# Trunk of grouped-query attention, squared-ReLU MLPs and a gated depthwise convolution

A Trainium2 kernel in Tile, and a series of changes to it. Each change is traced through the code, then its result is given.

The kernel keeps activations feature-major in eight 128-row tiles and forms most large products on TensorE from high and low `F32R` parts, three matmuls per product in `passes`. Weights stream through the `raw` buffers and are split ahead of use. The remaining modulation vectors are computed in 80 small units, which `mod_run` places among the attention and MLP work on VectorE. Attention runs 96 steps (16 heads by 6 key tiles) with the order of TensorE, ScalarE and VectorE fixed by `tc.manual_schedule`; where no order is fixed, the scheduler orders ready work. Semaphores follow from the tracked reads and writes of each tile, and a tagged tile waits for a released slot of its tag before its first write.

## The inputs

The reference program's inputs, by name, type and shape:

~~~text
x: float32 [1, 512, 1024]
c: float32 [1, 1024]
ctx: float32 [1, 256, 1024]
c_ctx: float32 [1024]
norm1_g: float32 [2, 1024]
norm2_g: float32 [2, 1024]
mod_w: float32 [2, 1024, 6144]
mod_b: float32 [2, 6144]
mlp_up: float32 [2, 1024, 4096]
mlp_down: float32 [2, 4096, 1024]
gqa_w_qkv: float32 [1, 1024, 1536]
gqa_q_g: float32 [1, 64]
gqa_k_g: float32 [1, 64]
gqa_w_o: float32 [1, 1024, 1024]
conv_w_pw1: float32 [1, 1024, 2048]
conv_b_pw1: float32 [1, 2048]
conv_w_dw: float32 [1, 31, 1024]
conv_b_dw: float32 [1, 1024]
conv_ln_g: float32 [1, 1024]
conv_ln_b: float32 [1, 1024]
conv_w_pw2: float32 [1, 1024, 1024]
conv_b_pw2: float32 [1, 1024]
diff_w_qkv: float32 [0, 1024, 3072]
diff_q_g: float32 [0, 64]
diff_k_g: float32 [0, 64]
diff_lam_q1: float32 [0, 64]
diff_lam_k1: float32 [0, 64]
diff_lam_q2: float32 [0, 64]
diff_lam_k2: float32 [0, 64]
diff_subln_g: float32 [0, 128]
diff_w_o: float32 [0, 1024, 1024]
swa_w_qkv: float32 [0, 1024, 1536]
swa_q_g: float32 [0, 64]
swa_k_g: float32 [0, 64]
swa_sink: float32 [0, 16]
swa_w_o: float32 [0, 1024, 1024]
~~~

## The kernel

This version passes the check below. Parts that the changes do not touch are left out, as marked.

~~~python
from contextlib import ExitStack
import numpy as np
import concourse.bass as bass
import concourse.tile as tile
from concourse import mybir
from concourse._compat import with_exitstack
F32 = mybir.dt.float32
F32R = mybir.dt.float32r
AF = mybir.ActivationFunctionType
ALU = mybir.AluOpType
AX = mybir.AxisListType
PSUM = bass.MemoryType.PSUM
P = 128
D = 1024
NT = D // P
SEQ = 512
CTX = 256
DFF = 4096
HD = 64
NH = 16
NKV = 4
NKEY = CTX + SEQ
NKT = NKEY // P
TAPS = 31
PAD = TAPS // 2
EPS = 1e-6
NPH = 4
NGRP = D * NPH // P
NBLK = 7
SHUF = 2
OFFJ = 6
LASTD = 3
KVCUT = [2, 3, 4]
NU = 16
KP = (0, 3)
QP = (1, 0)
RM = ((1, 1), (1, 1))
SPLIT = (3,)
POOLW = (43, 44)
WOT = ((4, 4, 0), (0, 0, 0))
FULL = [t for t in range(NKT) if t not in SPLIT]
B0 = 1
NCONV = (8, 4)
STOP = False
START = [
# ... lines 46 to 310 left out
SHORT = (0, 1, 2, 4)
def taps_of(blocks):
    return [(NPH * sh + d + PAD, d, sh) for sh in range(-4, 5) for d in range(1 - NPH, NPH)
            if sh + 4 in blocks and 0 <= NPH * sh + d + PAD < TAPS]
ENDS = taps_of([0, 8])
ALL_ENDS = ENDS + taps_of([B0])
PAR = [("cc", 16), ("sel", 2), ("mask", 2), ("mask2", 2), ("b01", 16), ("modb", 96), ("n1g", 16), ("n2g", 16), ("bpw1", 16), ("bdw", 8), ("lng", 8), ("lnb", 8), ("bpw2", 8), ("wend", NT * len(ALL_ENDS))]
POFF = {}
# ... lines 319 to 322 left out
NPAR = _o
HS = [slice(0, 256), slice(256, 512)]
CST = [("ident", P), ("cos", 4 * 32), ("sin", 4 * 32), ("qg", HD), ("kg", HD), ("i32", 32)]
COFF = {}
# ... lines 327 to 330 left out
NCST = _o
@with_exitstack
def trunk(ctx: ExitStack, tc: tile.TileContext, par, cst, xT, cT, modp, modt, wqkv, wo, up, down, pw1, wtoe, pw2, out):
    nc = tc.nc
    pers = ctx.enter_context(tc.tile_pool(name="pers", bufs=1))
    wraw = ctx.enter_context(tc.tile_pool(name="wraw", bufs=2))
    whl = ctx.enter_context(tc.tile_pool(name="whl", bufs=4))
    sm = ctx.enter_context(tc.tile_pool(name="sm", bufs=4))
    tp = ctx.enter_context(tc.tile_pool(name="tp", bufs=1))
    def tmp(n=512, dt=F32):
        return tp.tile([P, n], dt, tag="t", name="t", bufs=6)
    ps = ctx.enter_context(tc.tile_pool(name="ps", bufs=1, space=PSUM))
    rr = [0]
    def mm_bank():
        i = rr[0] % 5
        rr[0] += 1
        if i < 3:
            return ps.tile([P, 512], F32, tag="mm", name="mm", bufs=3)
        return ps.tile([P, 512], F32, tag="pv", name="pv", bufs=2)
    def sn_bank():
        return ps.tile([P, 512], F32, tag="sn", name="sn", bufs=3)
    def ms_bank():
        return ps.tile([P, 512], F32, tag="sn", name="sn", bufs=3)
    par_t = pers.tile([P, NPAR], F32, name="par_t")
    nc.sync.dma_start(par_t, par)
    def pcol(name, i=0, n=1):
        o, _ = POFF[name]
        return par_t[:, o + i:o + i + n]
    cst_t = pers.tile([P, NCST], F32, name="cst_t")
    ident = cst_t[:, 0:P]
    sel = pcol("sel", 0, 2)[0:4]
    ones = pers.tile([P, P], F32, name="ones")
    nc.vector.memset(ones, 1.0)
    inv_d = pers.tile([P, P], F32, name="inv_d")
    nc.vector.memset(inv_d, 1.0 / D)
    ident_r = pers.tile([P, P], F32R, name="ident_r")
    def act_set(name):
        tc.keep_in_program_order(nc.scalar.preload_act_table_set(name))
    act_set("natural_log_exp_and_others")
    sil = pers.tile([P, NT, 2], F32, name="sil")
    sil4 = pers.tile([P, NT * 4 + 96], F32R, name="sil4")
    nc.vector.memset(sil4[:, NT * 4:].bitcast(F32), 0.0)
    s4 = sil4[:, 0:NT * 4].rearrange("p (k q) -> p k q", q=4)
    cc = pcol("cc", 0, 16).rearrange("p (k q) -> p k q", q=2)
    nc.scalar.activation(sil, cc, AF.Exp, scale=-1.0)
    nc.vector.tensor_scalar(out=sil, in0=sil, scalar1=1.0, scalar2=None, op0=ALU.add)
    nc.vector.reciprocal(out=sil, in_=sil)
    nc.vector.tensor_tensor(out=sil, in0=sil, in1=cc, op=ALU.mult)
    nc.scalar.copy(s4[:, :, 0:2], sil)
    nc.vector.tensor_tensor(out=s4[:, :, 2:4], in0=sil, in1=s4[:, :, 0:2].bitcast(F32), op=ALU.subtract)
    hh, hl = [], []
    spare = [pers.tile([P, SEQ], F32, tag=f"{n}{j}", name="m2") for j in range(4, NT) for n in ("hh", "hl")]
    extra = [None, ()]
    def split_parts(raw, pos):
# ... lines 385 to 388 left out
        def cast(i):
            hi = pool.tile([P, 1024], F32R, tag="whi", name="whi", bufs=4)
            lo = pool.tile([P, 1024], F32R, tag="wlo", name="wlo", bufs=4)
            nc.scalar.copy(hi, raw[:, i * 1024:(i + 1) * 1024])
            res.append((hi, lo))
        def low(i, eng=nc.gpsimd if pos in POOLW else nc.vector):
            hi, lo = res[i]
            eng.tensor_tensor(out=lo, in0=raw[:, i * 1024:(i + 1) * 1024], in1=hi.bitcast(F32), op=ALU.subtract)
        def part(i, *e):
            cast(i)
            low(i, *e)
        def at(o, n):
            hi, lo = res[o // 1024]
            o %= 1024
            return hi[:, o:o + n], lo[:, o:o + n]
        return lambda *e: part(0, *e), lambda *e: part(1, *e), at, {f"{n}{i}": lambda f=f, i=i: f(i) for n, f in (("C", cast), ("L", low)) for i in range(2)}
    def split_pair(raw):
# ... lines 406 to 409 left out
        def cast(i):
            o, n, names = cuts[i]
            hi = extra[0].tile([P, 1024], F32R, tag="whi", name="whi", bufs=4)
            lo = extra[0].tile([P, 1024], F32R, tag="wlo", name="wlo", bufs=4)
# ... lines 414 to 421 left out
        def add(out, a, b, op=ALU.add):
            nc.vector.tensor_tensor(out=out, in0=a, in1=b, op=op)
# ... lines 424 to 429 left out
    PAIR_ORDER = ("c0", "l0", "a21", "a11", "c1", "l1", "a12", "c2", "l2", "s3", "c3", "l3")
    def split(raw, pos):
        if pos in paired:
            at, steps = split_pair(raw)
# ... lines 434 to 452 left out
    mlp_pos = []
    paired = set()
    def mlp_w(l):
        start = len(wlist)
        ups = []
        for kind, g, *i in mlp_order():
            if kind == "u":
                ups.append(len(wlist))
                if g >= NCONV[l]:
                    paired.add(len(wlist))
                wlist.append(up[l, g])
            else:
                wlist.append(down[l, g, i[0]])
        mlp_pos.append((start, set(ups)))
    mlp_w(0)
    for i in range(8):
        wlist.append(pw1[i])
    for i in range(4):
        wlist.append(pw2[i])
    mlp_w(1)
    wready = []
    wpos = [0]
    def w_load():
        raw = wraw.tile([P, 2048], F32, tag="raw", name="raw")
        nc.sync.dma_start(raw, wlist[wpos[0]])
        wpos[0] += 1
        return raw, wpos[0] - 1
    def w_fetch():
        if wpos[0] < len(wlist):
            wready.append(split(*w_load()))
# ... lines 483 to 492 left out
    def w_next(ahead=1):
        while len(wready) < 1 + ahead and wpos[0] < len(wlist):
            w_fetch()
        return wready.pop(0)
    def w_prefetch(n):
        while len(wready) < n and wpos[0] < len(wlist):
            w_fetch()
    def rsqrt_small(v, n):
        s = sm.tile([P, 8], F32, tag="s1", name="s1")
        nc.scalar.activation(s[:, :n], v, AF.Ln)
        r0 = sm.tile([P, 8], F32, tag="s2", name="s2")
        nc.scalar.activation(r0[:, :n], s[:, :n], AF.Exp, scale=-0.5)
        t = sm.tile([P, 8], F32, tag="s3", name="s3")
        nc.vector.tensor_tensor(out=t[:, :n], in0=r0[:, :n], in1=r0[:, :n], op=ALU.mult)
        nc.vector.scalar_tensor_tensor(out=t[:, :n], in0=t[:, :n], scalar=-0.5, in1=v, op0=ALU.mult, op1=ALU.mult)
        r = sm.tile([P, 8], F32, tag="s4", name="s4")
        nc.vector.scalar_tensor_tensor(out=r[:, :n], in0=t[:, :n], scalar=1.5, in1=r0[:, :n], op0=ALU.add, op1=ALU.mult)
        return r
    def rstd_bcast(sqs, st, rb):
# ... lines 512 to 517 left out
        v = sm.tile([P, 8], F32, tag="s0", name="s0")
# ... lines 519 to 526 left out
    class SqAcc:
        def __init__(self, eng):
            self.t = [None, None]
            self.eng = eng
        def add(self, src, hf):
            s = tmp(256)
            nc.scalar.activation(s, src, AF.Square)
            if self.t[hf] is None:
                self.t[hf] = pers.tile([P, 256], F32, tag="sqa", name="sqa", bufs=4)
                self.eng.tensor_copy(self.t[hf], s)
            else:
                self.eng.tensor_tensor(out=self.t[hf], in0=self.t[hf], in1=s, op=ALU.add)
    def norm_half(sq, hf, A, B, full=None):
        if hf == 0:
            norm_half.sn = [sn_bank(), sn_bank()]
# ... lines 542 to 548 left out
    def pair_gemm(evac, after, ticks=(0, 0, 0)):
        mod_run(ticks[0])
        ws = [w_next(1), w_next(1)]
        accs = [mm_bank() for _ in range(4)]
        for hf in range(2):
            hs = HS[hf]
            for k in range(NT):
                for i in range(4):
                    passes(accs[i][:, hs], *ws[i // 2](k * 256 + i % 2 * P, P), hh[k][:, hs], hl[k][:, hs],
                           k == 0, k == NT - 1)
            if evac is not None:
                for i in range(4):
                    evac(i, hf, accs[i][:, hs])
            mod_run(ticks[1 + hf])
            if after is not None:
                after(hf)
        return accs
# ... lines 566 to 571 left out
    def passes(acc, ahi, alo, bhi, blo, first, last):
        nc.tensor.matmul(acc, lhsT=ahi, rhs=bhi, start=first, stop=False)
        nc.tensor.matmul(acc, lhsT=ahi, rhs=blo, start=False, stop=False)
        nc.tensor.matmul(acc, lhsT=alo, rhs=bhi, start=False, stop=last)
    mcol = pers.tile([P, 12, NT], F32, name="mcol")
    gcol = pers.tile([P, 12, NT], F32, name="gcol")
    modi = {}
    sbc = pers.tile([P, D], F32, name="sbc")
    def mod_slot(l, v):
        return l * 6 + v
    mod_raw = []
    def mod_fetch():
        if len(mod_raw) + mod_pos[0] < len(mod_units):
            idx, b, i = mod_units[mod_pos[0] + len(mod_raw)]
            raw = wraw.tile([P, 1024], F32, tag="mraw", name="mraw", bufs=2)
            nc.sync.dma_start(raw, modt[idx, b, :, i * 1024:(i + 1) * 1024])
            mod_raw.append(raw)
    def mod_unit(raw, idx, b, i):
        l, v = MODV[idx]
        s = mod_slot(l, v)
        nc.vector.scalar_tensor_tensor(
            out=tmp(1024, mybir.dt.bfloat16), in0=raw, scalar=1.0, in1=sbc, op0=ALU.mult, op1=ALU.mult,
            accum_out=mcol[:, s, 2 * b + i:2 * b + i + 1])
        if b == 3 and i == 1:
            mod_final(l, v)
    def mod_final(l, v):
        s = mod_slot(l, v)
        mb = pcol("modb", l * 48 + v * 8, 8)
        nc.vector.tensor_tensor(out=mcol[:, s], in0=mcol[:, s], in1=mb, op=ALU.add)
        if v in (1, 4):
            g = pcol("n1g" if v == 1 else "n2g", l * 8, 8)
            nc.vector.scalar_tensor_tensor(out=gcol[:, s], in0=mcol[:, s], scalar=1.0, in1=g, op0=ALU.add, op1=ALU.mult)
    MODV = [(0, 2), (0, 3), (0, 4), (0, 5)] + [(1, v) for v in range(6)]
    mod_units = [(i, b, h) for i in range(10) for b in range(4) for h in range(2)]
    mod_pos = [0]
    def mod_run(k):
        for _ in range(k):
            if mod_pos[0] < len(mod_units):
                while len(mod_raw) < 2 and len(mod_raw) + mod_pos[0] < len(mod_units):
                    mod_fetch()
                u = mod_units[mod_pos[0]]
                mod_pos[0] += 1
                mod_unit(mod_raw.pop(0), *u)
                mod_fetch()
    def col(l, v, j):
        return mcol[:, mod_slot(l, v), j:j + 1]
    def acol(l, v, j):
        return gcol[:, mod_slot(l, v), j:j + 1]
    def squares_hi(mp, at, key, r):
        ah = mp.tile([P, SEQ], F32R, tag="ah", name="ah", bufs=8)
        al = mp.tile([P, SEQ], F32R, tag="al", name="al", bufs=8)
        nc.scalar.activation(r, r, AF.Square)
        nc.scalar.copy(ah, r)
        at[key] = (ah, al)
        return ah, al
    def squares_lo(al, r, ah):
        nc.vector.tensor_tensor(out=al, in0=r, in1=ah.bitcast(F32), op=ALU.subtract)
    def squares(mp, at, key, r):
        ah, al = squares_hi(mp, at, key, r)
        squares_lo(al, r, ah)
    def relu2(mp, at, key, acc):
        r = tmp()
        nc.scalar.activation(r, acc, AF.Relu)
        squares(mp, at, key, r)
    def quads(mp, full):
        forms = {n: [mp.tile([P, 4, 256], F32R, name=f"{n}{e}") for e in "hl"] for n in ("t2", "t3", "t4")}
        first, second = HS
        def quad(j):
            b = {}
            for i in (j, j + 4):
                hf = slice(0, SEQ) if full is None else first
                b[i] = tmp() if full is None else full[i]
                nc.vector.tensor_tensor(out=b[i][:, hf], in0=hh[i][:, hf].bitcast(F32),
                                        in1=hl[i][:, hf].bitcast(F32), op=ALU.add)
            b11, b12, b21, b22 = (b[i][:, hs] for i in (j, j + 4) for hs in HS)
            pair = [tmp(), tmp()]
            t1, t2, t3, t4 = (t[:, hs] for t in pair for hs in HS)
            nc.vector.tensor_tensor(out=t1, in0=b11, in1=b12, op=ALU.subtract)
            nc.vector.scalar_tensor_tensor(out=t2, in0=t1, scalar=-1.0, in1=b22, op0=ALU.mult, op1=ALU.subtract)
            nc.vector.tensor_tensor(out=t3, in0=b22, in1=b12, op=ALU.subtract)
            nc.vector.scalar_tensor_tensor(out=t4, in0=t2, scalar=-1.0, in1=b21, op0=ALU.mult, op1=ALU.subtract)
            for n, t in (("t2", t2), ("t3", t3), ("t4", t4)):
                hi, lo = (f[:, j] for f in forms[n])
                nc.scalar.copy(hi, t)
                nc.vector.tensor_tensor(out=lo, in0=t, in1=hi.bitcast(F32), op=ALU.subtract)
        def t1_split():
            for j in range(4):
                b, t1 = tmp(), tmp(256)
                nc.vector.tensor_tensor(out=b, in0=hh[j].bitcast(F32), in1=hl[j].bitcast(F32), op=ALU.add)
                nc.vector.tensor_tensor(out=t1, in0=b[:, first], in1=b[:, second], op=ALU.subtract)
                nc.scalar.copy(hh[j][:, second], t1)
                nc.vector.tensor_tensor(out=hl[j][:, second], in0=t1, in1=hh[j][:, second].bitcast(F32), op=ALU.subtract)
        at = {n: [(f[0][:, k], f[1][:, k]) for k in range(4)] for n, f in forms.items()}
        at["b11"] = [(hh[k][:, first], hl[k][:, first]) for k in range(4)]
        at["b21"] = [(hh[k + 4][:, first], hl[k + 4][:, first]) for k in range(4)]
        at["b22"] = [(hh[k + 4][:, second], hl[k + 4][:, second]) for k in range(4)]
        at["t1"] = [(hh[k][:, second], hl[k][:, second]) for k in range(4)]
        return at, quad, t1_split
# ... lines 670 to 675 left out
    def mlp(l, v, after):
        final = after is None
        sq = SqAcc(nc.vector)
        first, second = HS
        with tc.tile_pool(name=f"mlp{l}", bufs=1) as mp:
            at = {}
            start, ups = mlp_pos[l]
            full = None if l == 0 else [mp.tile([P, SEQ], F32, tag="ah" if j % 2 else "al", name="hf", bufs=8) for j in range(NT)]
            extra[0], extra[1] = mp, ups
            proj_residual(l, v, norm_mlp(l, full))
            accs = pair_gemm(None, None)
            if l == 0:
                mod_run(8)
            for i in range(4):
                relu2(mp, at, i, accs[i])
            t, quad, t1_split = quads(mp, full)
            if l:
                for j in range(4):
# ... lines 694 to 708 left out
            dense = [False]
            def d_unit(auto=True):
                g, j = downs.pop(0)
                if j % 4 == 0:
# ... lines 713 to 727 left out
                def down(n=1):
                    for _ in range(min(n, len(downs))):
                        d_unit(False)
                def mod():
                    if l == 0:
                        mod_run(1)
# ... lines 734 to 778 left out
            ET = mybir.EngineType
# ... lines 780 to 830 left out
    with ExitStack() as st0:
        ap = st0.enter_context(tc.tile_pool(name="ap", bufs=1))
# ... lines 833 to 841 left out
        def q4_pair():
            return [ap.tile([P, 1024], F32, tag="q4", name="mraw0", bufs=4) for _ in range(2)]
        mvq = {}
        ab = pers.tile([P, 4, 2, 2, 2], F32, name="ab")
        kv_acc = [mm_bank() for _ in range(3)]
        def pv_bank():
            return ps.tile([P, 512], F32, tag="pv", name="pv", bufs=2)
# ... lines 849 to 854 left out
        eps_t = pers.tile([P, 1], F32, name="eps_t")
        nc.vector.memset(eps_t, EPS)
        sel68 = pers.tile([P, 2], F32R, name="sel68")
        nc.scalar.copy(sel68, pcol("mask2", 0, 2))
        sh4 = pers.tile([P, 4 * 4 + 96], F32R, name="sh4")
# ... lines 860 to 864 left out
        def load_c(i):
            t = ap.tile([P, 2 * CTX], F32, tag="u", name="cx", bufs=NU)
# ... lines 867 to 869 left out
        def load_x(j):
            t = ap.tile([P, SEQ], F32, tag="kk", name="x0", bufs=8)
            nc.sync.dma_start(t, xT[:, j])
            x0.append(t)
        mraw0 = [[None, None] for _ in range(4)]
        raw0 = wraw.tile([P, 2048], F32, tag="raw", name="raw")
        early = [whl.tile([P, 1024], F32, tag=tag, name="m1", bufs=4) for tag in ("whi", "wlo")]
# ... lines 877 to 890 left out
        mraw0[0][1] = mod_load(0, 1, [wraw.tile([P, 1024], F32, tag="mraw", name="mraw", bufs=2) for _ in range(2)])
# ... lines 892 to 895 left out
        rinv = {"c": ap.tile([P, CTX], F32, name="rbc_s"), "x": ap.tile([P, SEQ], F32, tag="vt", name="rbx_s")}
        width = {"c": CTX, "x": SEQ}
        hc = [None] * NT
        rcol = pers.tile([P, 8], F32, name="rcol")
        ecol = pers.tile([P, 8], F32, name="ecol")
        for j in range(NT):
            hh.append(pers.tile([P, SEQ], F32R, tag=f"hh{j}", name=f"hh{j}"))
            hl.append(pers.tile([P, SEQ], F32R, tag=f"hl{j}", name=f"hl{j}"))
        engines = {"V": nc.vector, "P": nc.gpsimd}
        tiles, rows, w_hl, tots, msq, lrow, l_r, srow = {}, {}, {}, {}, {}, {}, {}, {}
        def u_tile(name, dt=F32R):
            return ap.tile([P, 512], dt, tag="u", name=name, bufs=NU)
        def mod_hi(b, v, q):
            tiles[b, v, q] = [u_tile("mhi")]
            nc.scalar.copy(tiles[b, v, q][0], mraw0[b][v][q])
# ... lines 911 to 924 left out
        def mod_row(b, v):
            rows[b, v] = tmp()[0:4, 0:256]
            nc.scalar.copy(rows[b, v], regions[b, v][0:4])
# ... lines 928 to 942 left out
        def source(k, j):
            return cx[j] if k == "c" else x0[j]
        def target(k, j):
            if k == "x":
                return hh[j], hl[j]
            if hc[j] is None:
                hc[j] = ap.tile([P, 2, CTX], F32R, tag="u", name="hc", bufs=NU)
            return hc[j][:, 0], hc[j][:, 1]
        def coef(v, k, j):
            c = 1 if k == "c" else 0
            return ab[:, j // 2, v, j % 2, c:c + 1]
        def scaled_hi(k, j):
            nc.scalar.activation(target(k, j)[0], source(k, j), AF.Identity, scale=coef(0, k, j))
# ... lines 956 to 959 left out
        def shifted_a(k, j):
            tiles[k, j] = tmp(width[k])
            nc.scalar.activation(tiles[k, j], source(k, j), AF.Identity, scale=coef(0, k, j))
        def shifted_b(k, j):
            nc.vector.scalar_tensor_tensor(out=tiles[k, j], in0=rinv[k], scalar=coef(1, k, j), in1=tiles[k, j],
                                           op0=ALU.mult, op1=ALU.add)
        def shifted_hi(k, j):
            nc.scalar.copy(target(k, j)[0], tiles[k, j])
        def shifted_lo(k, j):
            hi, lo = target(k, j)
            nc.vector.tensor_tensor(out=lo, in0=tiles[k, j], in1=hi.bitcast(F32), op=ALU.subtract)
        def kv_raw(p):
            r = raw0 if p < 2 else raw1[0]
            return r[:, p % 2 * 1024:(p % 2 + 1) * 1024]
        def kv_hi(p):
            w_hl[p] = [whl.tile([P, 1024], F32R, tag=tag, name=tag, bufs=4) for tag in ("whi", "wlo")]
            nc.scalar.copy(w_hl[p][0], kv_raw(p))
        def kv_lo(p, e):
            engines[e].tensor_tensor(out=w_hl[p][1], in0=kv_raw(p), in1=w_hl[p][0].bitcast(F32), op=ALU.subtract)
        def kv_w(j):
            o = j % 2 * 512
            return [w[:, o:o + 512] for w in w_hl[j // 2]]
        added = [0] * NKT
        def kv_add(t, **kw):
            added[t] += 1
            nc.tensor.matmul(kv_acc[t], start=added[t] == 1, stop=added[t] == 3 * NT + 1, **kw)
# ... lines 986 to 1000 left out
        def square_add(k, i, e):
            engines[e].tensor_tensor(out=tots[k], in0=tots[k], in1=tiles["sq", k, i], op=ALU.add)
# ... lines 1003 to 1008 left out
        def mean_out(k):
            msq[k] = tmp(width[k])
            nc.scalar.copy(msq[k], rbx if k == "x" else rbc[:, :CTX])
# ... lines 1012 to 1035 left out
        def sh_zero():
            srow[0] = u_tile("sr")
            nc.gpsimd.memset(srow[0].bitcast(F32), 0.0)
# ... lines 1039 to 1056 left out
        def stat_mm():
            for t in range(NKT):
                nc.tensor.matmul(col_bank[:, 2 * t:2 * t + 2], lhsT=l_r[t], rhs=sel68[0:68], start=True, stop=True)
        def stat_cols():
            v = sm.tile([P, 8], F32, tag="s0", name="s0")
            c = sm.tile([P, 8], F32, tag="s5", name="s5")
# ... lines 1063 to 1068 left out
        def kv_shift(t):
            kv_add(t, lhsT=l_r[t], rhs=srow[0][0:68])
# ... lines 1071 to 1074 left out
        def sil_mm(i):
            tiles["sb", i] = sn_bank()
            nc.tensor.matmul(tiles["sb", i], lhsT=ones, rhs=tiles["dg", i], start=True, stop=True)
        def sil_out(i):
            nc.scalar.copy(sbc[:, i * 512:(i + 1) * 512], tiles["sb", i])
# ... lines 1080 to 1083 left out
        ET = mybir.EngineType
# ... lines 1085 to 1089 left out
        tq = ap.tile([P, 4, 2, HD], F32, name="tq")
        tk = ap.tile([P, 4, 2, HD], F32, name="tk")
        for t_, gname in ((tk, "kg"), (tq, "qg")):
            go = COFF[gname][0]
            for ci, cn in enumerate(("cos", "sin")):
                co = COFF[cn][0]
                for hf in range(2):
                    with tc.issue_after(tiles["pool"].ins):
                        nc.gpsimd.tensor_tensor(
                            out=t_[:, :, ci, hf * 32:(hf + 1) * 32],
                            in0=cst_t[:, co:co + 128].rearrange("p (t d) -> p t d", t=4),
                            in1=cst_t[:, go + hf * 32:go + (hf + 1) * 32].unsqueeze(1).to_broadcast([P, 4, 32]),
                            op=ALU.mult)
        kg = cst_t[:, COFF["kg"][0]:COFF["kg"][0] + HD]
        with tc.issue_after(tiles["pool"].ins):
            nc.gpsimd.tensor_copy(ident_r, ident)
        def vview(t):
            return t.rearrange("p t (a b d) -> p t a b d", a=2, b=3)
        vt = ap.tile([P, len(FULL), 6 * HD], F32, tag="vt", name="vt")
        nc.gpsimd.memset(vview(vt)[:, :, :, 1, :], 1.0)
        if SPLIT:
            vh = ap.tile([P, len(SPLIT), 6 * HD], F32R, name="vh")
            vl = ap.tile([P, len(SPLIT), 6 * HD], F32R, name="vl")
            nc.gpsimd.memset(vview(vh)[:, :, :, 1, :].bitcast(F32), 1.0)
            nc.gpsimd.memset(vview(vl)[:, :, :, 1, :].bitcast(F32), 0.0)
        knat = []
        for t in range(NKT // 2):
            kt2 = ap.tile([P, 2, NKV, HD], F32, tag="u", name="knat", bufs=NU)
            knat += [kt2[:, 0], kt2[:, 1]]
        qnat = [ap.tile([P, NH * HD], F32, tag="q4", name="qnat", bufs=4).rearrange("p (h d) -> p h d", d=HD) for t in range(4)]
        k1 = [ap.tile([P, NKEY], F32R, tag="kk", name=f"k1_{i}", bufs=8) for i in range(NKV)]
        k2 = [ap.tile([P, NKEY], F32R, tag="kk", name=f"k2_{i}", bufs=8) for i in range(NKV)]
        def head_rstd(acc, nh, t):
            s = tmp()
            nc.scalar.activation(s[:, :nh * HD], acc[:, :nh * HD], AF.Square)
            ss = sm.tile([P, 8], F32, tag="s0", name="s0")
# ... lines 1126 to 1143 left out
        def scale_heads(dst, r, nh):
            return nc.gpsimd.tensor_tensor(out=dst, in0=dst, in1=r[:, :nh].unsqueeze(2).to_broadcast([P, nh, HD]), op=ALU.mult)
# ... lines 1146 to 1193 left out
        def q_prep(pr):
# ... lines 1195 to 1199 left out
            qt[pr] = ap.tile([P, SEQ], F32, tag="u", name="qt", bufs=NU)
            nc.scalar.copy(qt[pr], tps)
        def q_copy(pr, e):
            q1 = ap.tile([P, SEQ], F32R, tag="u", name="q1", bufs=NU)
            q2 = ap.tile([P, SEQ], F32R, tag="u", name="q2", bufs=NU)
# ... lines 1205 to 1209 left out
        def row_max(h, tt):
            q1, _ = qs[h]
            kv = h // 4
            if tt == 0:
                nmx[h] = sm.tile([P, 4, 2], F32, tag="nm", name="nm")
            for b in range(2):
                sn = sn_bank()
                nc.tensor.matmul(sn[:, :384], lhsT=q1[:, tt * P:(tt + 1) * P], rhs=k1[kv][:, b * 384:(b + 1) * 384],
                                 start=True, stop=True)
                nc.vector.tensor_reduce(out=nmx[h][:, tt, b:b + 1], in_=sn[:, :384], op=ALU.max, axis=AX.X)
        def max_diag(h):
            nm = sm.tile([P, 4], F32R, tag="nn", name="nn")
            nc.vector.tensor_reduce(out=nm, in_=nmx.pop(h), op=ALU.max, axis=AX.X, negate=True)
            return nm
        def max_row(h, nm):
            mb = ms_bank()
            for tt in range(4):
                nc.tensor.matmul(mb[:, tt * P:(tt + 1) * P], lhsT=nm[:, tt:tt + 1].to_broadcast([P, P]), rhs=ident_r,
                                 start=True, stop=True)
            nc.scalar.copy(qs[h][1][HD:HD + 1], mb[HD:HD + 1])
        for c in range(2):
            ws = [w_next(), w_next(1 - c)]
            for tt in range(4):
                acc = mm_bank()
                qkv_gemm(acc, lambda k: hh[k][:, tt * P:(tt + 1) * P], lambda k: hl[k][:, tt * P:(tt + 1) * P], ws)
                r = head_rstd(acc, 8, tt + 2)
                dst = qnat[tt][:, c * 8:(c + 1) * 8]
                rope(acc, 8, tq[:, tt], dst)
                last_scale = scale_heads(dst, r, 8)
                if (c, tt) == KP:
                    k_prep()
                if (c, tt) == QP:
# ... lines 1242 to 1249 left out
        def scores(h, t):
            q1, q2 = qs[h]
            kv = h // 4
            s = ps.tile([P, 512], F32, tag="mm", name="mm", bufs=3)
            nc.tensor.matmul(s, lhsT=k1[kv][:, t * P:(t + 1) * P], rhs=q1, start=True, stop=False)
            nc.tensor.matmul(s, lhsT=k2[kv][0:HD + 1, t * P:(t + 1) * P], rhs=q2[0:HD + 1], start=False, stop=True)
            p_ = ap.tile([P, SEQ], F32, tag="u", name="pp", bufs=NU)
# ... lines 1257 to 1259 left out
            hl_ = whl.tile([P, 1024], F32R, tag="whi" if SPLIT.index(t) % 2 else "wlo", name="phl")
            nc.scalar.activation(hl_[:, 0:512], s, AF.Exp, scale=1.0 / 8.0)
            return p_, hl_
        def split_p(p_, hl_):
            if hl_ is not None:
                nc.vector.tensor_tensor(out=hl_[:, 512:1024], in0=p_, in1=hl_[:, 0:512].bitcast(F32), op=ALU.subtract)
# ... lines 1266 to 1276 left out
        def later(g, fn):
            tasks.setdefault(g, []).append(fn)
        def finish(g, h, pv):
            qs.pop(h)
            e = h % 2
            if e == 0:
                opair[0] = [ap.tile([P, SEQ], F32, tag="u", name=n, bufs=NU) for n in ("dn", "ou")]
# ... lines 1284 to 1288 left out
            if e == 1:
                j = h // 2
                rd = ap.tile([P, SEQ], F32, tag="u", name="rd", bufs=NU)
                def recip():
                    nc.scalar.activation(rd, dn, AF.Ln)
                    nc.scalar.activation(rd, rd, AF.Exp, scale=-1.0)
                def newton():
                    nc.vector.tensor_tensor(out=dn, in0=dn, in1=rd, op=ALU.mult)
                    nc.vector.scalar_tensor_tensor(out=rd, in0=dn, scalar=-2.0, in1=rd, op0=ALU.add, op1=ALU.mult)
                def scale():
                    nc.vector.scalar_tensor_tensor(out=ou, in0=ou, scalar=-1.0, in1=rd, op0=ALU.mult, op1=ALU.mult)
                def hi():
                    nc.scalar.copy(hh[j], ou)
                def lo():
                    fin[0] = nc.vector.tensor_tensor(out=hl[j], in0=ou, in1=hh[j].bitcast(F32), op=ALU.subtract)
                last = h == NH - 1
                for k, fn in enumerate((recip, newton, scale, hi, lo)):
                    later(g if last else g + 1 + k, fn)
        pend = {}
        pvs = {}
        with tc.manual_schedule(engines={mybir.EngineType.PE, mybir.EngineType.Activation, mybir.EngineType.DVE}):
            for g in range(NH * NKT + 3):
                h, t = divmod(g, NKT)
                if h < NH:
                    if t == 0:
                        pvs[h] = ps.tile([P, 512], F32, tag="pv", name="pv", bufs=2)
                    pend[g] = scores(h, t)
                if h < NH:
                    split_p(*pend[g])
                if g >= 2 and g - 2 < NH * NKT:
                    wh, wt_ = divmod(g - 2, NKT)
                    weigh(wh, wt_, pvs[wh], *pend.pop(g - 2))
# ... lines 1321 to 1323 left out
                if 2 <= ah < NH:
                    if ai < 4:
                        row_max(ah, ai)
                    elif ai == 4:
                        dgs[ah] = max_diag(ah)
                        later(g + 2, lambda ah=ah: max_row(ah, dgs.pop(ah)))
                for lead, fn in ((11, lambda p: q_prep(p)), (10, lambda p: q_copy(p, 0)), (6, lambda p: q_copy(p, 1))):
                    p, m = divmod(g + lead, 12)
                    if m == 0 and 1 <= p < NH // 2:
                        fn(p)
                while tasks.get(g):
                    tasks[g].pop(0)()
                if t == 2 and h < NH:
                    mod_run(2 if h % 4 == 0 and h < 12 else 1 if h < 13 else 0)
                if g == NH * NKT - 12:
                    w_prefetch(1)
    def proj_residual(l, v, after):
        sq = SqAcc(nc.vector)
        for half in range(2):
            def evac(i, hf, acc):
                j = half * 4 + i
                hs = HS[hf]
                nc.vector.scalar_tensor_tensor(out=x[j][:, hs], in0=acc, scalar=col(l, v, j), in1=x[j][:, hs],
                                               op0=ALU.mult, op1=ALU.add)
                sq.add(x[j][:, hs], hf)
            pair_gemm(evac, (lambda hf: after(sq, hf)) if half else None, WOT[half] if l == 0 else (0, 0, 0))
    def norm_mlp(l, full):
        return lambda sq, hf: norm_half(sq, hf, lambda j: acol(l, 4, j), lambda j: col(l, 3, j), full)
    def norm_conv(sq, hf):
        norm_half(sq, hf, lambda j: acol(1, 1, j), lambda j: col(1, 0, j))
    xp = ctx.enter_context(tc.tile_pool(name="xp", bufs=1))
    x = [xp.tile([P, SEQ], F32, name=f"x{j}") for j in range(NT)]
    for j in range(NT):
        nc.sync.dma_start(x[j], xT[:, j])
    rr[0] += 2
    mlp(0, 2, norm_conv)
    mod_run(80)
    with ExitStack() as st1:
        cp = st1.enter_context(tc.tile_pool(name="cp", bufs=1))
        act_set("sigmoid_and_others")
        gb = sm.tile([P, 8], F32, tag="gb", name="gb", bufs=1)
        nc.vector.tensor_tensor(out=gb, in0=mcol[:, mod_slot(1, 2)], in1=pcol("bpw2", 0, 8), op=ALU.mult)
        wt = cp.tile([P, NGRP, NBLK * NPH], F32, name="wt")
        nc.sync.dma_start(wt, wtoe)
        z = []
        us, ugs = [], []
        zsum = cp.tile([P, SEQ], F32, name="zsum")
        cb = cp.tile([P, SEQ], F32, name="cb")
        qs = cp.tile([P, SEQ], F32, name="qs")
        ds_ = cp.tile([P, SEQ], F32, name="ds_")
        inv_h = cp.tile([P, P], F32, name="inv_h")
        nc.gpsimd.memset(inv_h, 2.0 / D)
        i32 = cst_t[:, COFF["i32"][0]:COFF["i32"][0] + 32]
        def end_taps(j, dst):
            src = ugs[j].rearrange("p (s i) -> p s i", s=NPH)
            dst = dst.rearrange("p (s i) -> p s i", s=NPH)
            for n, (k, d, sh) in enumerate(ALL_ENDS if j in SHORT else ENDS):
                so = slice(max(0, -d), NPH - max(0, d))
                si = slice(so.start + d, so.stop + d)
                io = slice(max(0, -sh), P - max(0, sh))
                ii = slice(io.start + sh, io.stop + sh)
                nc.vector.scalar_tensor_tensor(out=dst[:, so, io], in0=src[:, si, ii], scalar=pcol("wend", j * len(ALL_ENDS) + n),
                                               in1=dst[:, so, io], op0=ALU.mult, op1=ALU.add)
        def conv(j):
            u = us[j]
            cv = ps.tile([P, 512], F32, tag="pv", name="pv", bufs=2)
            last = j == NT - 1
            cvs = [cv] * NPH
            if last:
                cvs[LASTD:] = [mm_bank()] * (NPH - LASTD)
            zj = cp.tile([P, SEQ], F32, name=f"z{j}")
            off = None
            if j >= OFFJ:
                off = cp.tile([P, SEQ], F32, tag="off", name="off", bufs=2)
                nc.vector.tensor_scalar(out=off, in0=cb, scalar1=-1.0, scalar2=None, op0=ALU.mult)
                end_taps(j, off)
            for gq in range(4):
                tz = cp.tile([P, NBLK, P], F32, tag="tz", name="tz", bufs=5)
                b0 = 1 if j in SHORT else 0
                nc.vector.tensor_tensor(
                    out=tz[:, b0:].rearrange("p b (s c) -> p (b s) c", s=NPH),
                    in0=i32.unsqueeze(1).to_broadcast([P, (NBLK - b0) * NPH, 32]),
                    in1=wt[:, j * 4 + gq, b0 * NPH:].unsqueeze(2).to_broadcast([P, (NBLK - b0) * NPH, 32]), op=ALU.mult)
                for b in range(b0, NBLK):
                    nc.tensor.matmul(cvs[gq][:, gq * P:(gq + 1) * P], lhsT=tz[:, b], rhs=u[:, gq, b + B0:b + B0 + P],
                                     start=b == b0, stop=b == NBLK - 1)
            z.append(zj)
            for s in range(NPH):
                for gq in range(4):
                    ch = slice(gq * 32, (gq + 1) * 32)
                    dst, src = zj[ch, s * P:(s + 1) * P], cvs[gq][s * 32:(s + 1) * 32, gq * P:(gq + 1) * P]
                    if last and gq < LASTD:
                        nc.vector.scalar_tensor_tensor(out=dst, in0=src, scalar=pcol("bdw", j)[ch],
                                                       in1=off[ch, s * P:(s + 1) * P], op0=ALU.add, op1=ALU.add)
                    else:
                        nc.scalar.activation(dst, src, AF.Identity, bias=pcol("bdw", j)[ch])
                if last and s % 2:
                    center(j, s // 2, off)
            if off is None:
                end_taps(j, zj)
            if j < 4:
                if j == 0:
                    nc.gpsimd.tensor_copy(zsum, zj)
                else:
                    nc.gpsimd.tensor_tensor(out=zsum, in0=zsum, in1=zj, op=ALU.add)
                if j == 3:
                    m = ms_bank()
                    nc.tensor.matmul(m, lhsT=inv_h, rhs=zsum, start=True, stop=True)
                    nc.scalar.copy(cb, m)
                    for i in range(8):
                        center(i // 2, i % 2)
            elif not last:
                for hf in range(2):
                    center(j, hf, off)
        def center(j, hf, off=None):
            hs = HS[hf]
            if off is None:
                nc.vector.tensor_tensor(out=z[j][:, hs], in0=z[j][:, hs], in1=cb[:, hs], op=ALU.subtract)
            else:
                ch = slice(LASTD * 32 if j == NT - 1 else 0, P)
                nc.vector.tensor_tensor(out=z[j][ch, hs], in0=z[j][ch, hs], in1=off[ch, hs], op=ALU.add)
            s = tmp(256)
            nc.scalar.activation(s, z[j][:, hs], AF.Square)
            if j == 0:
                nc.vector.tensor_copy(qs[:, hs], s)
                nc.vector.tensor_copy(ds_[:, hs], z[j][:, hs])
            else:
                nc.vector.tensor_tensor(out=ds_[:, hs], in0=ds_[:, hs], in1=z[j][:, hs], op=ALU.add)
                nc.vector.tensor_tensor(out=qs[:, hs], in0=qs[:, hs], in1=s, op=ALU.add)
        for j in range(NT):
# ... lines 1454 to 1465 left out
            u = cp.tile([P, 4, P + 8], F32, tag="u", name="u", bufs=3)
            nc.gpsimd.memset(u[:, :, 0:4], 0.0)
            nc.gpsimd.memset(u[:, :, P + 4:], 0.0)
            ug = cp.tile([P, SEQ], F32, tag="ug", name="ug", bufs=3)
            nc.vector.scalar_tensor_tensor(out=ug, in0=accs[0], scalar=pcol("bpw1", j), in1=sg, op0=ALU.add, op1=ALU.mult)
            ugs.append(ug)
            for gq in range(4):
                for s in range(NPH):
                    dst, src = u[s * 32:(s + 1) * 32, gq, 4:P + 4], ug[gq * 32:(gq + 1) * 32, s * P:(s + 1) * P]
                    if gq < SHUF:
                        nc.scalar.copy(dst, src)
                    else:
                        nc.gpsimd.tensor_copy(dst, src)
            us.append(u)
            nc.scalar.activation(x[j], x[j], AF.Identity, bias=gb[:, j:j + 1])
            if j:
                conv(j - 1)
        act_set("natural_log_exp_and_others")
        conv(NT - 1)
        md, eq = sn_bank(), sn_bank()
        rs = [None, None]
        for hf in range(2):
            hs = HS[hf]
            nc.tensor.matmul(md[:, hs], lhsT=inv_d, rhs=ds_[:, hs], start=True, stop=True)
            nc.tensor.matmul(eq[:, hs], lhsT=inv_d, rhs=qs[:, hs], start=True, stop=True)
            m2 = tmp(256)
            nc.scalar.activation(m2, md[:, hs], AF.Square)
            var = cp.tile([P, 256], F32, name=f"var{hf}")
            nc.vector.scalar_tensor_tensor(out=var, in0=eq[:, hs], scalar=EPS, in1=m2, op0=ALU.add, op1=ALU.subtract)
            r0 = cp.tile([P, 256], F32, name=f"r0_{hf}")
            nc.scalar.activation(r0, var, AF.Ln)
            nc.scalar.activation(r0, r0, AF.Exp, scale=-0.5)
            rs[hf] = (var, r0)
        act_set("silu_and_others")
        for hf in range(2):
            hs = HS[hf]
            var, r0 = rs[hf]
            t = tmp(256)
            nc.vector.tensor_tensor(out=t, in0=r0, in1=r0, op=ALU.mult)
            nc.vector.tensor_tensor(out=t, in0=t, in1=var, op=ALU.mult)
            nc.vector.scalar_tensor_tensor(out=r0, in0=t, scalar=-3.0, in1=r0, op0=ALU.add, op1=ALU.mult)
            for j in range(NT):
                n = z[j][:, hs]
# ... lines 1509 to 1516 left out
def _layout(inp):
    f = np.float32
    a = {k: np.asarray(v) for k, v in inp.items()}
    def cols(v):
        return np.ascontiguousarray(v.reshape(-1, P).T)
    par = np.zeros((P, NPAR), f)
    def put(name, v):
        o, w = POFF[name]
        par[:, o:o + w] = v
# ... lines 1526 to 1540 left out
    par[:4, POFF["sel"][0]:POFF["sel"][0] + 2] = np.tile(np.eye(2, dtype=f), (2, 1))
    for o in (0, 64):
        par[o:o + 2, POFF["mask2"][0]:POFF["mask2"][0] + 2] = 1
    for o in (0, 32, 64):
        par[o:o + 4, POFF["mask"][0]:POFF["mask"][0] + 2] = np.tile(np.eye(2, dtype=f), (2, 1))
    rows = SEQ // 64
    row = np.repeat(np.arange(rows, dtype=f), 64)
    col = np.tile(np.arange(64, dtype=f), rows)
# ... lines 1549 to 1556 left out
    def fm(v):
        return np.ascontiguousarray(v.T.reshape(NT, P, -1).transpose(1, 0, 2))
    def ktile(w, n):
        kt = w.shape[0] // P
        return w.reshape(kt, P, -1, n).transpose(2, 1, 0, 3).reshape(-1, P, kt * n)
# ... lines 1562 to 1573 left out
    for l, n in enumerate(NCONV):
        for i, (half, m) in enumerate(((1, 0), (0, 0), (0, 1), (1, 1))):
            upw[l, n:, :, i * 512:(i + 1) * 512] = quad[l, half, :, :, n:, m].transpose(2, 1, 0, 3).reshape(16 - n, P, 512)
    dn = a["mlp_down"].reshape(2, 8, 4, P, 2, 512).transpose(0, 1, 4, 3, 2, 5).reshape(2, 8, 2, P, 2048)
    w1 = a["conv_w_pw1"][0].reshape(NT, P, 2, NT, P).transpose(3, 1, 0, 2, 4).reshape(NT, P, 2048)
    cst[:, COFF["i32"][0]:] = np.tile(np.eye(32, dtype=f), (NPH, 1))
    wd = a["conv_w_dw"][0]
    wt = np.zeros((NPH, 32, NGRP, NBLK, NPH), f)
    for si in range(NPH):
        for b in range(NBLK):
            for so in range(NPH):
                k = NPH * (b + B0 - 4) + si - so + PAD
                if 0 <= k < TAPS:
                    wt[si, :, :, b, so] = wd[k].reshape(NGRP, 32).T
    wt = wt.reshape(P, NGRP, NBLK * NPH)
    put("wend", wd[[k for k, _, _ in ALL_ENDS]].reshape(len(ALL_ENDS), NT, P).transpose(2, 1, 0).reshape(P, -1))
    res = {
        "par": par, "cst": cst,
        "xT": fm(a["x"][0].reshape(P, NPH, D).transpose(1, 0, 2).reshape(SEQ, D)), "cT": fm(a["ctx"][0]).reshape(P, NT * CTX),
        "modp": modp, "modt": modt, "wqkv": wqkv, "wo": ktile(a["gqa_w_o"][0], 256),
        "up": upw, "down": dn, "pw1": w1, "wtoe": wt, "pw2": ktile(a["conv_w_pw2"][0], 256),
    }
    return {k: np.ascontiguousarray(v) for k, v in res.items()}
_ORDER = ["par", "cst", "xT", "cT", "modp", "modt", "wqkv", "wo", "up", "down", "pw1", "wtoe", "pw2"]
def kernel(**inputs):
# ... lines 1599 to 1603 left out
    for name in _ORDER:
        v = lay[name]
        arrays[f"in_{name}_dram"] = v
        args.append(nc.dram_tensor(f"in_{name}_dram", v.shape, mybir.dt.from_np(v.dtype), kind="ExternalInput").ap())
    args.append(nc.dram_tensor("out_0_dram", (P, NT, SEQ), F32, kind="ExternalOutput").ap())
# ... lines 1609 to 1614 left out
~~~

## The check

Each version is built for the chip and then run in the instruction-level simulator with its race detector on. The run must end, and the outputs must be finite and agree with the reference within bounds. A version can fail by a data race (a PSUM bank conflict among them), a semaphore race, a deadlock, NaN or inf, wrong values, a read of memory that it has not written, or a refusal by the build. The simulator fills memory that was never written with NaN and refuses most reads of bytes that still belong to an earlier tile. Tile gives a tile its slot at its first write; tiles of one tag take their slots in the order in which the code first writes them, while other ready work may be reordered; a deadlock over slots is found when the kernel is built.

## Change 1, to the kernel above

~~~diff
--- before.py
+++ after.py
@@ -363,7 +363,8 @@
     nc.vector.memset(ones, 1.0)
     inv_d = pers.tile([P, P], F32, name="inv_d")
     nc.vector.memset(inv_d, 1.0 / D)
-    ident_r = pers.tile([P, P], F32R, name="ident_r")
+    ones_r = pers.tile([P, P], F32R, name="ones_r")
+    nc.scalar.copy(ones_r, ones)
     def act_set(name):
         tc.keep_in_program_order(nc.scalar.preload_act_table_set(name))
     act_set("natural_log_exp_and_others")
@@ -586,9 +587,18 @@
             raw = wraw.tile([P, 1024], F32, tag="mraw", name="mraw", bufs=2)
             nc.sync.dma_start(raw, modt[idx, b, :, i * 1024:(i + 1) * 1024])
             mod_raw.append(raw)
-    def mod_unit(raw, idx, b, i):
+    def mod_unit(raw, idx, b, i, pool):
         l, v = MODV[idx]
         s = mod_slot(l, v)
+        if pool is not None:
+            n = 1024
+            nc.gpsimd.tensor_tensor(out=raw, in0=raw, in1=sbc, op=ALU.mult)
+            while n > 32:
+                n //= 2
+                nc.gpsimd.tensor_tensor(out=raw[:, :n], in0=raw[:, :n], in1=raw[:, n:2 * n], op=ALU.add)
+            o = idx * 128 + (2 * b + i) * 16
+            nc.gpsimd.tensor_tensor(out=pool[:, o:o + 16], in0=raw[:, :16], in1=raw[:, 16:32], op=ALU.add)
+            return
         nc.vector.scalar_tensor_tensor(
             out=tmp(1024, mybir.dt.bfloat16), in0=raw, scalar=1.0, in1=sbc, op0=ALU.mult, op1=ALU.mult,
             accum_out=mcol[:, s, 2 * b + i:2 * b + i + 1])
@@ -604,14 +614,14 @@
     MODV = [(0, 2), (0, 3), (0, 4), (0, 5)] + [(1, v) for v in range(6)]
     mod_units = [(i, b, h) for i in range(10) for b in range(4) for h in range(2)]
     mod_pos = [0]
-    def mod_run(k):
+    def mod_run(k, pool=None):
         for _ in range(k):
             if mod_pos[0] < len(mod_units):
                 while len(mod_raw) < 2 and len(mod_raw) + mod_pos[0] < len(mod_units):
                     mod_fetch()
                 u = mod_units[mod_pos[0]]
                 mod_pos[0] += 1
-                mod_unit(mod_raw.pop(0), *u)
+                mod_unit(mod_raw.pop(0), *u, pool)
                 mod_fetch()
     def col(l, v, j):
         return mcol[:, mod_slot(l, v), j:j + 1]
@@ -1101,8 +1111,6 @@
                             in1=cst_t[:, go + hf * 32:go + (hf + 1) * 32].unsqueeze(1).to_broadcast([P, 4, 32]),
                             op=ALU.mult)
         kg = cst_t[:, COFF["kg"][0]:COFF["kg"][0] + HD]
-        with tc.issue_after(tiles["pool"].ins):
-            nc.gpsimd.tensor_copy(ident_r, ident)
         def vview(t):
             return t.rearrange("p t (a b d) -> p t a b d", a=2, b=3)
         vt = ap.tile([P, len(FULL), 6 * HD], F32, tag="vt", name="vt")
@@ -1218,14 +1226,16 @@
                                  start=True, stop=True)
                 nc.vector.tensor_reduce(out=nmx[h][:, tt, b:b + 1], in_=sn[:, :384], op=ALU.max, axis=AX.X)
         def max_diag(h):
-            nm = sm.tile([P, 4], F32R, tag="nn", name="nn")
+            nm = sm.tile([P, 4], F32, tag="nn", name="nn")
             nc.vector.tensor_reduce(out=nm, in_=nmx.pop(h), op=ALU.max, axis=AX.X, negate=True)
-            return nm
-        def max_row(h, nm):
+            dg = tmp(512, F32R)
+            nc.vector.tensor_tensor(
+                out=dg.rearrange("p (t q) -> p t q", t=4), in0=ident.unsqueeze(1).to_broadcast([P, 4, P]),
+                in1=nm.unsqueeze(2).to_broadcast([P, 4, P]), op=ALU.mult)
+            return dg
+        def max_row(h, dg):
             mb = ms_bank()
-            for tt in range(4):
-                nc.tensor.matmul(mb[:, tt * P:(tt + 1) * P], lhsT=nm[:, tt:tt + 1].to_broadcast([P, P]), rhs=ident_r,
-                                 start=True, stop=True)
+            nc.tensor.matmul(mb, lhsT=ones_r, rhs=dg, start=True, stop=True)
             nc.scalar.copy(qs[h][1][HD:HD + 1], mb[HD:HD + 1])
         for c in range(2):
             ws = [w_next(), w_next(1 - c)]
@@ -1304,6 +1314,7 @@
                 last = h == NH - 1
                 for k, fn in enumerate((recip, newton, scale, hi, lo)):
                     later(g if last else g + 1 + k, fn)
+        mparts = tmp(384)
         pend = {}
         pvs = {}
         with tc.manual_schedule(engines={mybir.EngineType.PE, mybir.EngineType.Activation, mybir.EngineType.DVE}):
@@ -1334,9 +1345,17 @@
                 while tasks.get(g):
                     tasks[g].pop(0)()
                 if t == 2 and h < NH:
-                    mod_run(2 if h % 4 == 0 and h < 12 else 1 if h < 13 else 0)
+                    with tc.issue_after(last_scale.ins):
+                        mod_run(2 if h % 4 == 0 and h < 12 else 1 if h < 13 else 0, mparts)
                 if g == NH * NKT - 12:
                     w_prefetch(1)
+        with tc.issue_after(fin[0].ins):
+            for i in range(2):
+                l, v = MODV[i]
+                nc.vector.tensor_reduce(out=mcol[:, mod_slot(l, v)],
+                                        in_=mparts[:, i * 128:(i + 1) * 128].rearrange("p (n q) -> p n q", q=16),
+                                        op=ALU.add, axis=AX.X)
+                mod_final(l, v)
     def proj_residual(l, v, after):
         sq = SqAcc(nc.vector)
         for half in range(2):
@@ -1426,12 +1445,6 @@
                     nc.gpsimd.tensor_copy(zsum, zj)
                 else:
                     nc.gpsimd.tensor_tensor(out=zsum, in0=zsum, in1=zj, op=ALU.add)
-                if j == 3:
-                    m = ms_bank()
-                    nc.tensor.matmul(m, lhsT=inv_h, rhs=zsum, start=True, stop=True)
-                    nc.scalar.copy(cb, m)
-                    for i in range(8):
-                        center(i // 2, i % 2)
             elif not last:
                 for hf in range(2):
                     center(j, hf, off)
@@ -1478,6 +1491,12 @@
                         nc.gpsimd.tensor_copy(dst, src)
             us.append(u)
             nc.scalar.activation(x[j], x[j], AF.Identity, bias=gb[:, j:j + 1])
+            if j == OFFJ + 1:
+                m = ms_bank()
+                nc.tensor.matmul(m, lhsT=inv_h, rhs=zsum, start=True, stop=True)
+                nc.scalar.copy(cb, m)
+                for i in range(8):
+                    center(i // 2, i % 2)
             if j:
                 conv(j - 1)
         act_set("natural_log_exp_and_others")
~~~

The change builds the row maxima from `ones_r` and a diagonal tile, moves the attention-phase `mod_unit` sums to GpSimd through `mparts`, and moves the `cb` matmul to `j == OFFJ + 1`. Two things are to be checked: whether `mparts` keeps its `t` slot and holds all 256 columns when reduced into `mcol`, and whether every `center` call finds `cb`, `qs` and `ds_` already written.

`mparts = tmp(384)` takes one of six `t` slots, first written by the unit at `h == 0`. Its last readers are the two `tensor_reduce` calls after the loop, so the slot is held until then. Heads 0, 4 and 8 run 2 units and the other ten heads below 13 run 1, which is 16. With `o = idx * 128 + (2 * b + i) * 16` they fill columns 0 to 255, all that is reduced. This place holds.

Iteration `j` of the convolution loop calls `conv(j - 1)`, so `conv(4)` is written at `j == 5`. As 4 is below `OFFJ = 6`, `off` is None, and `elif not last` calls `center(4, 0, None)`, whose first instruction reads `cb[:, hs]`. The writer, `nc.scalar.copy(cb, m)`, stands under `j == OFFJ + 1`, that is 7.

A read waits only for writes traced before it. Here there is none, so `cb` is read before its bytes are its own. The same call next adds to `ds_` and `qs`, which `center(0, hf)` also first writes at `j == 7`, but the `cb` read comes first.

Verdict: it reads memory that it has not written, or goes out of bounds.

Result: the version read memory that it had not written, or went out of bounds.

~~~text
RuntimeError: Attempt to read data for sbuf tensor cb_7150 (id: 1185) accessed memory that's potentially conflicting with
  - whi_6506 (line 413, id: 1096)
~~~

## Change 2, to the kernel above

~~~diff
--- before.py
+++ after.py
@@ -1334,7 +1334,7 @@
                 while tasks.get(g):
                     tasks[g].pop(0)()
                 if t == 2 and h < NH:
-                    mod_run(2 if h % 4 == 0 and h < 12 else 1 if h < 13 else 0)
+                    mod_run(2 if h % 4 == 0 and h < 12 else 1)
                 if g == NH * NKT - 12:
                     w_prefetch(1)
     def proj_residual(l, v, after):
~~~

The change makes the attention loop run one modulation unit for each of the heads 13 to 15, where it ran none. Two things are to be checked: whether the `mraw` and `t` slots those units need can be free at their place in the fixed DVE order, and whether each `mod_final` still follows its eight units and precedes the first `col` or `acol` read.

With the new line the loop runs 19 units: numbers 0 to 15 through head 12 as the code stands, then 16, 17 and 18 at heads 13, 14 and 15. `mod_run` keeps two loaded `mraw` tiles ahead, so the tile of unit 16 is fetched after unit 14, at head 11. Each fetch that follows a unit reuses the slot of that unit, so its wait points backward. The `t` scratch of a unit is written by its one instruction and never read, so it is released with that instruction. The printed loop takes `t` nowhere else. Both slots can be had.

Units 16 to 18 fill columns 0 to 2 of `(0, 4)`. In the first half of `proj_residual`, the ticks `(4, 4, 0)` run 19 to 22 and then 23 to 26, and unit 23 calls `mod_final(0, 4)`. Its reader, `norm_mlp`, is passed only when `half` is 1. `(0, 2)` and `(0, 3)` end at units 7 and 15. Later units keep their sequence, only three further on at each call, and the test against `len(mod_units)` stops the count at 80.

Verdict: it passes the check.

Result: the version passed the check.

## Change 3, to the kernel above

~~~diff
--- before.py
+++ after.py
@@ -1363,8 +1363,14 @@
         act_set("sigmoid_and_others")
         gb = sm.tile([P, 8], F32, tag="gb", name="gb", bufs=1)
         nc.vector.tensor_tensor(out=gb, in0=mcol[:, mod_slot(1, 2)], in1=pcol("bpw2", 0, 8), op=ALU.mult)
-        wt = cp.tile([P, NGRP, NBLK * NPH], F32, name="wt")
-        nc.sync.dma_start(wt, wtoe)
+        tzs = {}
+        def tz_load(j):
+            b0 = 1 if j in SHORT else 0
+            for gq in range(4):
+                tz = cp.tile([P, NBLK, P], F32, tag="tz", name="tz", bufs=8)
+                nc.sync.dma_start(tz[:, b0:], wtoe[j * 4 + gq, :, b0:])
+                tzs[j, gq] = tz
+        tz_load(0)
         z = []
         us, ugs = [], []
         zsum = cp.tile([P, SEQ], F32, name="zsum")
@@ -1373,7 +1379,6 @@
         ds_ = cp.tile([P, SEQ], F32, name="ds_")
         inv_h = cp.tile([P, P], F32, name="inv_h")
         nc.gpsimd.memset(inv_h, 2.0 / D)
-        i32 = cst_t[:, COFF["i32"][0]:COFF["i32"][0] + 32]
         def end_taps(j, dst):
             src = ugs[j].rearrange("p (s i) -> p s i", s=NPH)
             dst = dst.rearrange("p (s i) -> p s i", s=NPH)
@@ -1398,12 +1403,8 @@
                 nc.vector.tensor_scalar(out=off, in0=cb, scalar1=-1.0, scalar2=None, op0=ALU.mult)
                 end_taps(j, off)
             for gq in range(4):
-                tz = cp.tile([P, NBLK, P], F32, tag="tz", name="tz", bufs=5)
                 b0 = 1 if j in SHORT else 0
-                nc.vector.tensor_tensor(
-                    out=tz[:, b0:].rearrange("p b (s c) -> p (b s) c", s=NPH),
-                    in0=i32.unsqueeze(1).to_broadcast([P, (NBLK - b0) * NPH, 32]),
-                    in1=wt[:, j * 4 + gq, b0 * NPH:].unsqueeze(2).to_broadcast([P, (NBLK - b0) * NPH, 32]), op=ALU.mult)
+                tz = tzs.pop((j, gq))
                 for b in range(b0, NBLK):
                     nc.tensor.matmul(cvs[gq][:, gq * P:(gq + 1) * P], lhsT=tz[:, b], rhs=u[:, gq, b + B0:b + B0 + P],
                                      start=b == b0, stop=b == NBLK - 1)
@@ -1426,12 +1427,6 @@
                     nc.gpsimd.tensor_copy(zsum, zj)
                 else:
                     nc.gpsimd.tensor_tensor(out=zsum, in0=zsum, in1=zj, op=ALU.add)
-                if j == 3:
-                    m = ms_bank()
-                    nc.tensor.matmul(m, lhsT=inv_h, rhs=zsum, start=True, stop=True)
-                    nc.scalar.copy(cb, m)
-                    for i in range(8):
-                        center(i // 2, i % 2)
             elif not last:
                 for hf in range(2):
                     center(j, hf, off)
@@ -1478,6 +1473,14 @@
                         nc.gpsimd.tensor_copy(dst, src)
             us.append(u)
             nc.scalar.activation(x[j], x[j], AF.Identity, bias=gb[:, j:j + 1])
+            if j + 1 < NT:
+                tz_load(j + 1)
+            if j == 5:
+                m = ms_bank()
+                nc.tensor.matmul(m, lhsT=inv_h, rhs=zsum, start=True, stop=True)
+                nc.scalar.copy(cb, m)
+                for i in range(8):
+                    center(i // 2, i % 2)
             if j:
                 conv(j - 1)
         act_set("natural_log_exp_and_others")
@@ -1585,7 +1588,10 @@
                 k = NPH * (b + B0 - 4) + si - so + PAD
                 if 0 <= k < TAPS:
                     wt[si, :, :, b, so] = wd[k].reshape(NGRP, 32).T
-    wt = wt.reshape(P, NGRP, NBLK * NPH)
+    full = np.zeros((NGRP, NPH, 32, NBLK, NPH, 32), f)
+    for c in range(32):
+        full[:, :, c, :, :, c] = wt[:, c].transpose(1, 0, 2, 3)
+    wt = full.reshape(NGRP, P, NBLK, P)
     put("wend", wd[[k for k, _, _ in ALL_ENDS]].reshape(len(ALL_ENDS), NT, P).transpose(2, 1, 0).reshape(P, -1))
     res = {
         "par": par, "cst": cst,
~~~

The change loads the expanded convolution matrices by DMA into eight `tz` buffers instead of building them from `wt` and `i32`, and moves the `cb` matmul to `j == 5`. Two things are to be checked: whether `tz_load(j + 1)`, written ahead of `conv(j - 1)`, can obtain its slots without a deadlock, and whether `cb`, `qs` and `ds_` are written before any `center` call that reads them.

`tz_load(0)` fills four of the eight `tz` slots and `tz_load(1)` at `j == 0` the other four. At `j == 1`, `tz_load(2)` needs the slots of set 0, whose readers are the matmuls of `conv(0)`, written just after it. Slots are taken at the first write, so these DMAs wait, and with them any transfer that `nc.sync` issues behind them. The matmuls of `conv(0)` read set 0 and `us[0]`, both written in the code ahead of `tz_load(2)`, and nothing of set 2, so they proceed and release four slots. The same holds at each `j`: set `j + 1` waits for `conv(j - 1)`, whose matmuls read set `j - 1` and `us[j - 1]`, both written ahead of that load. No circle closes. The matrix keeps its content, since `full` places `wt[si, c, ...]` at row `si * 32 + c` and column `so * 32 + c`.

`conv(0)` to `conv(3)` are written at `j` from 1 to 4 and complete `zsum` and `z[0]` to `z[3]`. At `j == 5` the matmul and `nc.scalar.copy(cb, m)` come first. Then `center(0, hf)` copies into both halves of `qs` and `ds_`, and the centers of 1 to 3 add to them. Only afterwards does `conv(4)` call `center(4, hf)`; `conv(6)`, which builds `off` from `cb`, comes at `j == 7`.

Verdict: it passes the check.

Result: the version passed the check.

## Change 4, to the kernel above

~~~diff
--- before.py
+++ after.py
@@ -364,6 +364,7 @@
     inv_d = pers.tile([P, P], F32, name="inv_d")
     nc.vector.memset(inv_d, 1.0 / D)
     ident_r = pers.tile([P, P], F32R, name="ident_r")
+    nc.scalar.copy(ident_r, ident)
     def act_set(name):
         tc.keep_in_program_order(nc.scalar.preload_act_table_set(name))
     act_set("natural_log_exp_and_others")
~~~

The change adds a ScalarE copy of `ident` into `ident_r` directly after that tile is created, and keeps the later GpSimd copy. Two things are to be checked: whether the part of `cst_t` that `ident` names has been written before the new copy reads it, and whether both writes of `ident_r` are ordered ahead of the matmuls in `max_row`.

`ident` is `cst_t[:, 0:P]`, a view and not a copy. From the start of `trunk` down to the new line every statement is printed. The one transfer among them is `nc.sync.dma_start(par_t, par)`, which fills `par_t`; the two memsets fill `ones` and `inv_d`. `cst_t` is only created, by `pers.tile([P, NCST], F32, name="cst_t")`, and creating a tile writes nothing. A read is made to wait for writes traced ahead of it, and this read has none. Any load of `cst_t` is traced later, and as a later write of the same bytes it is ordered behind the copy. So `nc.scalar.copy(ident_r, ident)` reads 128 columns of `cst_t` that nothing has written.

The second place holds. `nc.gpsimd.tensor_copy(ident_r, ident)` overwrites the whole tile after the ScalarE write, and the matmuls in `max_row` are traced after both. On a chip the stray bytes in `ident_r` would therefore be replaced before those matmuls. What is broken is the check's rule against reading unwritten memory, and it is broken at the new copy.

Verdict: it reads memory that it has not written, or goes out of bounds.

Result: the version read memory that it had not written, or went out of bounds.

~~~text
RuntimeError: Attempt to read data for sbuf tensor cst_t_75 (id: 7) accessed memory that's uninitialized
~~~
